# A change to a kernel

A Trainium2 kernel in raw Bass. Each change is traced through the code before it is run; then its result is given, and at the end why.

## The inputs

From the reference program:

~~~python
D_MODEL = 1024
BATCH = 1
SEQ = 256
DEPTH = 2
CTX_LEN = 256
GRID_W = 64
DIFF_HEADS = 4
DIFF_HD = 64
DIFF_VD = 2 * DIFF_HD
MLA_HEADS = 8
MLA_NOPE = 64
MLA_ROPE = 32
MLA_VD = 64
MLA_Q_RANK = 384
MLA_KV_RANK = 256
FOURIER_GROUPS = 4
FOURIER_GROUP_DIM = 128
N_BRANCHES = 3
D_FF = 2816
Q_BLOCK = 128
ROPE_BASE = 10000.0
RMS_EPS = 1e-6
N_MOD = 9
DIFF_Q_W = DIFF_HEADS * 2 * DIFF_HD
DIFF_V_W = DIFF_HEADS * DIFF_VD
FOURIER_W = FOURIER_GROUPS * FOURIER_GROUP_DIM
MLA_OUT_W = MLA_HEADS * MLA_VD
IN_SIZES = (DIFF_Q_W, DIFF_Q_W, DIFF_V_W, MLA_Q_RANK, MLA_KV_RANK, MLA_ROPE, FOURIER_W, N_BRANCHES * D_MODEL)
IN_WIDTH = sum(IN_SIZES)
kernel_name = 'hybrid_diff_mla_fourier_macaron_dit'
_drawn_inputs = setup_inputs
def setup_inputs(seed: int = 0) -> dict:
    key = jax.random.key(seed)
    ks = jax.random.split(key, 24)
    def nrm(k, shape, s):
        return jax.random.normal(k, shape, jnp.float32) * s
    def gain(k, shape):
        return 1.0 + 0.02 * jax.random.normal(k, shape, jnp.float32)
    return {
        'x': nrm(ks[0], (BATCH, SEQ, D_MODEL), 1.0),
        'c': nrm(ks[1], (BATCH, D_MODEL), 1.0),
        'ctx': nrm(ks[2], (BATCH, CTX_LEN, D_MODEL), 1.0),
        'c_ctx': nrm(ks[3], (D_MODEL,), 1.0),
        'ada_w': nrm(ks[4], (DEPTH, D_MODEL, N_MOD * D_MODEL), 0.5 * D_MODEL ** -0.5),
        'ada_b': nrm(ks[5], (DEPTH, N_MOD * D_MODEL), 0.02),
        'norm_g': gain(ks[6], (DEPTH, 3, D_MODEL)),
        'ffn_w_in': nrm(ks[7], (DEPTH, 2, D_MODEL, 2 * D_FF), D_MODEL ** -0.5),
        'ffn_w_out': nrm(ks[8], (DEPTH, 2, D_FF, D_MODEL), D_FF ** -0.5),
        'w_in': nrm(ks[9], (DEPTH, D_MODEL, IN_WIDTH), D_MODEL ** -0.5),
        'diff_lambda': nrm(ks[10], (DEPTH, 4, DIFF_HD), 0.1),
        'diff_subln_g': gain(ks[11], (DEPTH, DIFF_VD)),
        'mla_q_norm_g': gain(ks[12], (DEPTH, MLA_Q_RANK)),
        'mla_w_uq': nrm(ks[13], (DEPTH, MLA_Q_RANK, MLA_HEADS * (MLA_NOPE + MLA_ROPE)), MLA_Q_RANK ** -0.5),
        'mla_kv_norm_g': gain(ks[14], (DEPTH, MLA_KV_RANK)),
        'mla_w_ukv': nrm(ks[15], (DEPTH, MLA_KV_RANK, MLA_HEADS * (MLA_NOPE + MLA_VD)), MLA_KV_RANK ** -0.5),
        'w_branch_diff': nrm(ks[16], (DEPTH, DIFF_V_W, D_MODEL), DIFF_V_W ** -0.5),
        'w_branch_mla': nrm(ks[17], (DEPTH, MLA_OUT_W, D_MODEL), MLA_OUT_W ** -0.5),
        'w_branch_fourier': nrm(ks[18], (DEPTH, FOURIER_W, D_MODEL), FOURIER_W ** -0.5),
        'w_out': nrm(ks[19], (DEPTH, D_MODEL, D_MODEL), D_MODEL ** -0.5),
        'final_norm_g': gain(ks[20], (D_MODEL,)),
    }
def setup_inputs(seed=0):
    import zlib
    import numpy as np
    out = dict(_drawn_inputs(seed))
    spreads = {}
    factors = {'norm_g': 6.937,
     'diff_lambda': 8.0,
     'diff_subln_g': 8.0,
     'mla_q_norm_g': 8.0,
     'mla_w_uq': 2.765,
     'mla_kv_norm_g': 8.0,
     'final_norm_g': 2.957}
    for name, (base, spread) in spreads.items():
        noise = np.random.default_rng([zlib.crc32(name.encode()), seed]).standard_normal(out[name].shape)
        drawn = base * np.exp(spread * noise) if base else spread * noise
        out[name] = __import__('jax').numpy.asarray(drawn.astype(out[name].dtype))
    for name, factor in factors.items():
        out[name] = (out[name] * factor).astype(out[name].dtype)
    return out
~~~

## The kernel

This version passes the check below. Parts that the changes do not touch are left out, as marked.

~~~python
import math
from contextlib import ExitStack, nullcontext
import concourse.bass as bass
from concourse import mybir
import numpy as np
F32 = mybir.dt.float32
F32R = mybir.dt.float32r
ACT = mybir.ActivationFunctionType
ALU = mybir.AluOpType
AX_X = mybir.AxisListType.X
ds = bass.ds
P = 128
D_MODEL, SEQ, CTX_LEN, DEPTH, GRID_W = 1024, 256, 256, 2, 64
TOK = CTX_LEN + SEQ
# ... lines 15 to 18 left out
DIFF_HEADS, DIFF_HD = 4, 64
MLA_HEADS, MLA_NOPE, MLA_ROPE, MLA_VD = 8, 64, 32, 64
MLA_QD = MLA_NOPE + MLA_ROPE
Q_RANK, KV_RANK = 384, 256
QC, KVC = Q_RANK // P, KV_RANK // P
# ... lines 24 to 36 left out
CTX, LAT = slice(0, CTX_LEN), slice(CTX_LEN, TOK)
S_X, S_C = 0, 1
# ... lines 39 to 45 stand in the diff
               "k23.0": "q01.0", "k23.1": "q01.1", "L2.1": "L1.1", "F0.0": "L2.0"}
FILLS = ["v0.1", "v1.0", "v1.1", "L0.0", "L0.1", "L1.0", "L1.1", "L2.0", "L2.1"]
FILL_EVERY = [2, 1]
DVE_LAM = 1 + DEPTH + 1
Y_TOTAL = DEPTH * (3 * DC + DIFF_HEADS + QC + KVC) + DC
def unit_plan():
# ... lines 52 to 55 left out
    def add(kind, n, w, counted=1):
        for _ in range(n):
# ... lines 58 to 76 left out
                c["d"] += DC
    for l in range(DEPTH):
# ... lines 79 to 85 stand in the diff
        c["g"] += DC * NB
        mark(("wout", l))
# ... lines 88 to 111 left out
def build(nc, A):
    M = MARKS
    with ExitStack() as ctx:
        def sb(name, shape, dt=F32):
            return ctx.enter_context(nc.sbuf_tensor(name, shape, dt))
        def sem(name):
            return ctx.enter_context(nc.semaphore(name))
# ... lines 119 to 124 left out
        R = sb("split_scratch", [P, 13312], F32R)
        S = sb("scratch", [P, 8192])
# ... lines 127 to 131 left out
        ident = sb("ident", [P, P])
# ... lines 133 to 147 left out
        eps = sb("eps", [P, 1])
        spare = sb("spare", [P, 1])
        sd = sb("norm_std", [P, 16])
# ... lines 151 to 164 stand in the diff
            return ap.rearrange(pat, **k)
        acc = SB[:, 1024:1536]
# ... lines 167 to 172 left out
        X = x[:].rearrange("p c n -> p (c n)")
        T = {("q", 0): 0, ("q", 1): 512, ("k", 0): 1024, ("k", 1): 1536,
             ("q", 2): 2048, ("q", 3): 2560, ("k", 2): 3072, ("k", 3): 3584}
        T = {k: X[:, a:a + 512] for k, a in T.items()}
# ... lines 177 to 189 stand in the diff
        DFT_C = v(SD[:, 1024:1536], "p (t n) -> p t n", t=2)
        DFT_S = v(SD[:, 1536:2048], "p (t n) -> p t n", t=2)
# ... lines 192 to 194 left out
        YDh, YDl = (v(R[:, a:a + 2048], "p (c n) -> p c n", c=4) for a in (0, 2048))
        MK = v(R[:, 4096:6144], "p (b z n) -> p b z n", b=2, z=2)
        MQ = v(R[:, 6144:8192], "p (b z n) -> p b z n", b=2, z=2)
        YFh, YFl = (v(R[:, a:a + 2048], "p (c n) -> p c n", c=4) for a in (4096, 6144))
        YMh, YMl = (v(R[:, a:a + 2048], "p (c n) -> p c n", c=4) for a in (8192, 10240))
        MG = v(S[:, 4096:8192], "p (m n) -> p m n", m=DC)
# ... lines 201 to 229 left out
        rb_used = sem("rb_used")
        y_ready = sem("y_ready")
        yhi_ready = sem("yhi_ready")
        ylo_ready = sem("ylo_ready")
# ... lines 234 to 237 left out
        evacuated = sem("evacuated")
# ... lines 239 to 242 left out
        krhi_ready = sem("krhi_ready")
        csq_ready = sem("csq_ready")
# ... lines 245 to 250 stand in the diff
        q_ready = sem("q_ready")
        qk_done = sem("qk_done")
        negmax_ready = sem("negmax_ready")
        exp_done = sem("exp_done")
        w_ready = sem("w_ready")
        tr_done = sem("tr_done")
        wt_ready = sem("wt_ready")
        pv_done = sem("pv_done")
        o_ready = sem("o_ready")
# ... lines 260 to 266 left out
        dve_chain = sem("dve_chain")
# ... lines 268 to 272 left out
        def width(both):
            return slice(0, TOK) if both else LAT
# ... lines 275 to 283 left out
        def att(l, n):
            return M[("pre", l, 1)]["u"] + n
        def fill_at(l, t):
            n, off = divmod(t, FILL_EVERY[l])
# ... lines 288 to 294 left out
        def item_list(l, heads):
            items, pairs = [], []
            for h in range(heads):
                for cols, nk in [(LAT, TOK)] + ([(CTX, CTX_LEN)] if l < DEPTH - 1 else []):
                    for t in range(2):
                        items.append((h, len(pairs), t, cols.start + t * P, nk))
                    pairs.append((h, cols, nk))
# ... lines 302 to 308 stand in the diff
            at = {k: 0 for k in KINDS}
            W = (1024, 1024)
            def load_units(u0, body):
                for j, (kind, w) in enumerate(body):
                    u, slot = u0 + j, (u0 + j) % RAW
                    if u >= RAW:
                        sp.wait_ge(split_ready, 2 * (u - RAW) + 2)
                    src = A[kind][at[kind]]
                    at[kind] += 1
                    if w[0] == w[1]:
                        dst = raw[:, slot, :, 0:w[0]]
                        src = src.rearrange("p (h n) -> p h n", h=2)
                    else:
                        dst = raw[:, slot].rearrange("p h n -> p (h n)")[:, 0:w[0] + w[1]]
                    sp.dma_start(dst, src).then_inc(raw_loaded[slot], 16)
            def load_ada(n):
                dst, loaded, _ = ada_home(n)
# ... lines 326 to 336 left out
            for dst, src in ((gains[:], A["norm_g"]),
# ... lines 338 to 340 left out
                sp.dma_start(dst, src).then_inc(consts_loaded, 16)
# ... lines 342 to 351 left out
            for l in range(DEPTH):
                load_ffn(l, 0)
                load_pair(l, 1, "proj")
# ... lines 355 to 367 stand in the diff
                sp.dma_start(x[:], saved).then_inc(x_back, 16)
                load_units(M[("merge", l)]["u"] + 6, [("merge", (1024, 512))] * (DC * NB - 6))
                load_units(M[("wout", l)]["u"], [("wout", (512, 512))] * DC)
                load_ffn(l, 1)
            sp.wait_ge(y_ready, Y_TOTAL)
            sp.dma_start(A["out"], out_y).then_inc(out_stored, 16)
# ... lines 374 to 380 stand in the diff
                pe.wait_ge(psum_free, FREE + q - 1 + i * per)
                return 2 * (q % 2)
            def product(out, wtile, hi, lo, first, last, m=P):
# ... lines 384 to 535 left out
            def tokens(u, b, k, hi, lo):
# ... lines 537 to 539 left out
                for t in (2 * b, 2 * b + 1):
                    rows = slice(t * P, (t + 1) * P)
# ... lines 542 to 555 left out
            def rotate(l, n):
                kind, h = ROPES[n]
                pe.wait_ge(evacuated, evac(l, f"{kind}{'01' if h < 2 else '23'}.{h % 2}"))
                if n >= 2:
                    pe.wait_ge(rot_used, len(ROPES) * l + n - 1)
# ... lines 561 to 567 stand in the diff
                ins.then_inc(tr_done, 1)
            def outputs(a, g, nk, rows, vcols):
                pe.wait_ge(wt_ready, a + 1)
                pe.wait_ge(o_ready, g)
                for kc in range(nk // P):
                    ins = nc.tensor.matmul(ps[rows, B_O, 0:256], Vt[:, kc, vcols], WT[:, g % 2, kc, :],
                                           start=(kc == 0), stop=(kc == nk // P - 1))
                ins.then_inc(pv_done, 1)
            def diff_attention(l):
                items, pairs = item_list(l, DIFF_HEADS)
                a0, g0 = done["item"], done["pair"]
                def scores(t):
                    h, g, _, col, nk = items[t]
                    if t == 0 or items[t - 1][0] != h:
                        pe.wait_ge(q_ready, done["head"] + h + 1)
                    if t >= 2:
                        pe.wait_ge(exp_done, a0 + t - 1)
                    b = 2 + 2 * (t % 2)
                    if t < 2:
                        pe.wait_ge(evacuated, evac(l, "q23.1" if t else "k01.1"))
                    q_hi, q_lo = Qh[:, h, col:col + P], Ql[:, h, col:col + P]
                    k_hi, k_lo = Kh[:, h, 0:nk], Kl[:, h, 0:nk]
                    for n, (q_, k_) in enumerate(((q_hi, k_hi), (q_lo, k_hi), (q_hi, k_lo))):
                        for m in range(2):
                            rows = slice(64 * m, 64 * m + 64)
                            ins = nc.tensor.matmul(ps[:, b + m, 0:nk], q_[rows], k_[rows],
                                                   start=(n == 0), stop=(n == 2), tile_position=(64 * m, 0))
                    ins.then_inc(qk_done, 1)
# ... lines 596 to 599 left out
                for t in range(len(items) + 3):
                    if t + 1 < len(items):
                        scores(t + 1)
# ... lines 603 to 608 stand in the diff
                        pe.wait_ge(evacuated, evac(l, f"v{h // 2}.1"))
                        outputs(a0 + t - 3, g0 + g, nk, slice(0, P), slice(h * P, (h + 1) * P))
                    if fill_at(l, t) is not None:
                        piece(l, fill_at(l, t))
# ... lines 613 to 618 stand in the diff
                pe.wait_ge(cacc_ready, 3 * (l + 1))
                means([(accKV, both, KV_RANK), (accQ, cols, Q_RANK)], B_LST)
                piece(l, "F0.0")
                done["norm"] += 1
                pe.wait_ge(rstd_ready, done["norm"])
# ... lines 624 to 626 left out
                pe.wait_ge(osq_ready, DIFF_HEADS * (l + 1))
                means([(Osq[:, h, :], cols, 2 * DIFF_HD) for h in range(DIFF_HEADS)], B_DST)
                piece(l, "F1.0")
                done["norm"] += 1
                pe.wait_ge(rstd_ready, done["norm"])
                pe.wait_ge(o_ready, done["pair"])
# ... lines 633 to 662 stand in the diff
                    h, g, _, col, nk = items[t]
# ... lines 664 to 691 stand in the diff
                pe.wait_ge(tables_loaded, 32 * (l + 1))
                jobs = [(g, cols) for g in range(FG) for cols, _ in streams(both)]
                k0 = done["four"]
# ... lines 695 to 780 left out
        def _(act):
            done = dict(norm=0, nt=0, y=0, item=0, pair=0, four=0, chain=0)
            def link(ins):
                done["chain"] += 1
                ins.then_inc(act_chain, 1)
                act.wait_ge(act_chain, done["chain"])
            def round_half(u, h, i=0, per=0, n=1):
                if u + i * per >= len(UNITS):
                    return
                w = UNITS[u + i * per][1][h]
                if h == 0:
                    act.wait_ge(raw_loaded[u % RAW], 16 * (u // RAW + 1) + i * (16 * per // RAW))
                if 2 * u + h >= 4:
                    act.wait_ge(half_used, 2 * u + h - 3 + i * (2 * per))
                nc.scalar.copy(wh[:, u % 2, h, 0:w], raw[:, u % RAW, h, 0:w]).then_inc(hi_ready, 1)
            def round_unit(u, i=0, per=0, n=1):
                for h in range(2):
                    round_half(u, h, i, per, n)
            def used(u, h, i=0, per=0):
                act.wait_ge(half_used, 2 * u + h + 1 + i * (2 * per))
# ... lines 801 to 860 left out
            def down(m, cols, final):
# ... lines 862 to 864 left out
                for first, n in ([(0, 1), (4, 1)] if end else [(0, DC // 4)]):
                    for i in range(n):
                        for j in range(first, first + 4):
                            u, q, d = m["u"] + j, m["q"] + j, m["d"] + j
                            round_unit(u + 2, i, 4, n)
                            if final:
                                act.wait_ge(psum_free, FREE + q + 1 + i * 4)
# ... lines 872 to 884 stand in the diff
                if g >= 2:
# ... lines 886 to 899 stand in the diff
                if b == 0:
# ... lines 901 to 903 left out
                nc.scalar.copy(Vt[:, 2 * b:2 * b + 2, 256 * n:256 * n + 256],
                               ps[:, b, :].rearrange("p (t n) -> p t n", t=2)).then_inc(evacuated, 1)
            def round_qk(l, n):
# ... lines 907 to 909 left out
                nc.scalar.copy((Qh if kind == "q" else Kh)[:, h, cols], T[kind, h][:, cols]).then_inc(qhi_ready, 1)
# ... lines 911 to 932 left out
            def diff_attention(l):
                items, pairs = item_list(l, DIFF_HEADS)
                a0, g0 = done["item"], done["pair"]
                for t in range(len(items) + 3):
# ... lines 937 to 943 stand in the diff
                        h, g, tq, _, nk = items[t - 2]
                        copy_transposed(a0 + t - 2, g0 + g, tq, nk)
# ... lines 946 to 948 left out
            def between(l):
# ... lines 950 to 953 left out
                def hi(dst, src, c):
                    act.wait_ge(y_ready, done["y"] + 1)
                    nc.scalar.copy(dst[:, c], src[:, c]).then_inc(yhi_ready, 1)
# ... lines 957 to 963 stand in the diff
                act.wait_ge(kr_ready, l + 1)
                for b in range(2):
                    nc.scalar.copy(MK[64:MLA_QD, b, 0, :], kr[64:MLA_QD, :]).then_inc(krhi_ready, 1)
# ... lines 967 to 1016 stand in the diff
            ada_stage(0)
            act.wait_ge(x_loaded, 16)
            for c in range(DC):
                act.wait_ge(acc_ready, FREE + c - 1)
# ... lines 1021 to 1023 left out
            act.wait_ge(dve_chain, DVE_LAM)
# ... lines 1025 to 1028 left out
            for l in range(DEPTH):
# ... lines 1030 to 1053 left out
                round_qk(l, 6)
                round_qk(l, 7)
# ... lines 1056 to 1064 stand in the diff
                for t in range(len(jobs) + 1):
                    if t < len(jobs):
# ... lines 1067 to 1071 left out
                    if t >= 1:
                        g, sc_ = jobs[t - 1]
                        act.wait_ge(yf_done, k0 + t)
                        nc.scalar.copy(YFh[:, g, sc_], ps[:, 6 + (t - 1) % 2, 0:SEQ]).then_inc(yf_hi, 1)
# ... lines 1076 to 1096 left out
            def link(ins):
                done["chain"] += 1
                ins.then_inc(pool_chain, 1)
                pool.wait_ge(pool_chain, done["chain"])
# ... lines 1101 to 1150 left out
        def _(dve):
            done = dict(norm=0, group=0, chunk=0, item=0, pair=0, qhi=0, four=0, chain=0, y=0, nt=0)
            def link(ins):
                done["chain"] += 1
                ins.then_inc(dve_chain, 1)
                dve.wait_ge(dve_chain, done["chain"])
            def split_half(u, h, i=0, per=0, n=1):
                if u + i * per >= len(UNITS):
                    return
                w = UNITS[u + i * per][1][h]
                dve.wait_ge(hi_ready, 2 * u + h + 1 + i * (2 * per))
                nc.vector.tensor_tensor(wl[:, u % 2, h, 0:w], raw[:, u % RAW, h, 0:w],
                                        wh[:, u % 2, h, 0:w].bitcast(F32), ALU.subtract).then_inc(split_ready, 1)
            def split_unit(u, i=0, per=0, n=1):
                for h in range(2):
                    split_half(u, h, i, per, n)
            def used(u, h, i=0, per=0):
                dve.wait_ge(half_used, 2 * u + h + 1 + i * (2 * per))
# ... lines 1169 to 1232 left out
            def down(m, both, turned=None, back=None):
# ... lines 1234 to 1237 left out
                for first, n in ([(0, 1), (4, 1)] if end else [(0, DC // 4)]):
                    for i in range(n):
                        for j in range(first, first + 4):
# ... lines 1241 to 1246 left out
                            for st, s_ in streams(both):
                                g = ghalf[:, s_, c:c + 1] if isinstance(c, int) else ghalf[:, s_, ds(c, 1)]
                                xt = tile(x, c)[:, st]
                                ins = nc.vector.scalar_tensor_tensor(out=xt, in0=ps[:, 2 * (q % 2), st], scalar=g,
# ... lines 1251 to 1289 left out
            def rope(l, n):
                kind, h = ROPES[n]
                src, tmp = T[kind, h][:, LAT], Of[:, 3, 256 * (n % 2):256 * (n % 2) + 256]
# ... lines 1293 to 1295 left out
                nc.vector.tensor_tensor(src, src, tmp, ALU.add).then_inc(rot_used, 1)
            def low_qk(l, n):
                kind, h = ROPES[n]
                hi, lo = (Qh, Ql) if kind == "q" else (Kh, Kl)
# ... lines 1300 to 1302 left out
                ins = nc.vector.tensor_tensor(lo[:, h, cols], T[kind, h][:, cols], hi[:, h, cols].bitcast(F32),
# ... lines 1304 to 1331 stand in the diff
            def after(l, name):
                if name is None:
# ... lines 1334 to 1339 left out
            def diff_attention(l):
                items, pairs = item_list(l, DIFF_HEADS)
                a0, g0 = done["item"], done["pair"]
# ... lines 1343 to 1349 stand in the diff
                    if t >= 3 and items[t - 3][2] == 1:
                        h, g = items[t - 3][:2]
                        take_output(g0 + g, Of[:, h, pairs[g][1]], slice(0, P))
# ... lines 1353 to 1358 left out
            def between(l):
                cols, all_ = width(l < DEPTH - 1), slice(0, TOK)
                nt = (cols.stop - cols.start) // P
                def scale(chunk, gain, c, bank):
                    nc.vector.scalar_tensor_tensor(out=chunk[:, c], in0=chunk[:, c], scalar=gain, in1=ps[:, bank, c],
                                                   op0=ALU.mult, op1=ALU.mult).then_inc(y_ready, 1)
                    done["y"] += 1
                def row_ready():
                    dve.wait_ge(rb_ready, done["group"] + 1)
                    done["group"] += 1
                def low(dst, hi, n, c):
                    dve.wait_ge(yhi_ready, done["chunk"] + 1)
                    nc.vector.tensor_tensor(dst[:, c], CQ[:, n, c], hi[:, c].bitcast(F32), ALU.subtract
                                            ).then_inc(ylo_ready, 1)
                    done["chunk"] += 1
                used(att(l, A_L + 2), 1)
                dve.wait_ge(cacc_ready, 3 * (l + 1))
# ... lines 1376 to 1382 stand in the diff
                                            ALU.subtract)
                g_q, g_kv = gq[:, l * QC:(l + 1) * QC], gkv[:, l * KVC:(l + 1) * KVC]
# ... lines 1385 to 1387 left out
                dve.drain().then_inc(rb_used, 1)
                row_ready()
                scale(CQ[:, 0, :], g_q[:, 0:1], cols, B_Q)
                low(CKl[:, 0, :], CKh[:, 0, :], QC, all_)
                scale(CQ[:, 1, :], g_q[:, 1:2], cols, B_Q)
# ... lines 1393 to 1452 stand in the diff
                                    ).then_inc(setup_ready, 1)
# ... lines 1454 to 1470 left out
            for l in range(DEPTH):
# ... lines 1472 to 1500 left out
                between(l)
# ... lines 1502 to 1508 stand in the diff
                    done["four"] += 1
                    dve.wait_ge(yf_hi, done["four"])
                    nc.vector.tensor_tensor(YFl[:, g, sc_], ps[:, 6 + t % 2, 0:SEQ], YFh[:, g, sc_].bitcast(F32),
                                            ALU.subtract).then_inc(yf_ready, 1)
                m = M[("merge", l)]
                for i in range(2):
                    for j in range(12):
# ... lines 1516 to 1522 left out
                        dst = tile(MG, mm)[:, cols]
# ... lines 1524 to 1578 left out
    return dict(rope_d=rope_d, rope_m=rope_m, rot_d=rotation(P, DIFF_HD, 0),
                dft=dft)
# ... lines 1581 to 1628 left out
def kernel(**inputs):
# ... lines 1630 to 1632 left out
    I = {k: _np.asarray(v_) for k, v_ in inputs.items()}
# ... lines 1634 to 1645 left out
    A = {k[3:]: nc.dram_tensor(k, v_.shape, F32, kind="ExternalInput").ap() for k, v_ in arrays.items()}
    A["out"] = nc.dram_tensor("out", (P, DC, SEQ), F32, kind="ExternalOutput").ap()
# ... lines 1648 to 1651 left out
~~~

## The check

Each version is built for the chip and then run in the instruction-level simulator with its race detector on. The run must end, and the outputs must be finite and agree with the reference within bounds. A version can fail by a data race, a semaphore race, a deadlock, NaN or inf, wrong values, a read of memory that it has not written, or a refusal by the build. The simulator fills memory that was never written with NaN and refuses most reads of bytes that still belong to an earlier tile.

## Change 1, to the kernel above

~~~diff
--- before.py
+++ after.py
@@ -39,7 +39,8 @@
 FREE = 2
 FREE_NX = 4
 ROPES = [("q", 0), ("k", 0), ("q", 1), ("k", 1), ("q", 2), ("q", 3), ("k", 2), ("k", 3)]
-A_Q23, A_K23, A_V, A_L, A_F, A_KVV, A_UK = 2, 3, 4, 6, 9, 11, 13
+A_Q23, A_K23, A_V, A_L, A_F, A_KVV = 2, 3, 4, 6, 9, 12
+A_UK = [11, *range(14, 21)]
 EVACS = ["q01.0", "q01.1", "k01.0", "k01.1", "q23.0", "q23.1", "k23.0", "k23.1", "v0.0", "v0.1", "v1.0", "v1.1",
          "L0.0", "L0.1", "L1.0", "L1.1", "L2.0", "F0.0", "F0.1", "F1.0", "F1.1", "kvv0.0", "kvv0.1", "kvv1.0", "kvv1.1"]
 BANK_BEFORE = {**{n: EVACS[i - 2] for i, n in enumerate(EVACS) if i >= 8 and n != "F0.1"},
@@ -79,7 +80,8 @@
         ffn(l, 0)
         mark(("pre", l, 1))
         for kind, n, w in (("proj", 8, (1024, 1024)), ("kr", 1, (1024, 1024)), ("proj", 2, (1024, 1024)),
-                           ("kvv", 2, (256, 256)), ("uk", MLA_HEADS, (QC * P, KVC * P))):
+                           ("uk", 1, (QC * P, KVC * P)), ("kvv", 2, (256, 256)),
+                           ("uk", MLA_HEADS - 1, (QC * P, KVC * P))):
             add(kind, n, w, 0)
         mark(("merge", l))
         add("merge", DC * NB, (1024, 512))
@@ -151,14 +153,14 @@
         rs = sb("norm_rstd", [P, 16])
         nlam = sb("neg_lambda", [P, DEPTH])
         lamp = sb("lambda_parts", [P, DEPTH, 2])
-        mx = sb("score_max", [P, 2, 2])
-        nm = sb("score_negmax", [P, 2, 2])
-        sm = sb("prob_sum", [P, 2, 2])
-        rr = sb("prob_rsum", [P, 2, 2])
+        nm = sb("score_negmax", [P, 4, 2])
+        sm = sb("prob_sum", [P, 8, 2])
+        rr = sb("prob_rsum", [P, 8, 2])
         ps = ctx.enter_context(nc.psum_tensor("ps", [P, 8, 512], F32))
         B_RB2, B_ADA, B_ST, B_RB = 4, 5, 6, 7
         B_TR, B_O, B_S = 6, 7, 2
         B_LST, B_DST, B_KV, B_Q = 3, 2, 4, 5
+        B_Y = 0, 1, 4, 5
         saved = nc.dram_tensor("x_saved", (P, DC, TOK), F32, kind="Internal").ap()
         SA, SB, SC, SD = (S[:, 2048 * k:2048 * (k + 1)] for k in range(4))
         def v(ap, pat, **k):
@@ -177,13 +179,14 @@
         CQ = v(X[:, 0:2560], "p (c n) -> p c n", c=5)
         accQ, accKV, sq_tmp = X[:, 2560:3072], X[:, 3072:3584], X[:, 3584:4096]
         kr = X[0:MLA_QD, 3584:4096]
-        YM = v(X[:, 0:2048], "p (c n) -> p c n", c=4)
+        YT = v(X[:, 0:2048], "p (t n) -> p t n", t=4)
         DFT_D = X[:, 2048:2304]
-        Pm = v(X[:, 2560:3584], "p (b n) -> p b n", b=2)
+        Pm = v(X[:, 2560:4096], "p (b n) -> p b n", b=3)
         Vt = v(SA, "p (t n) -> p t n", t=4)
         Pd = v(SB, "p (b m n) -> p b m n", b=2, m=2)
         Ff = v(SB, "p (g n) -> p g n", g=4)
         WT = v(SC, "p (b k n) -> p b k n", b=2, k=4)
+        WT4 = v(SC, "p (b k n) -> p b k n", b=4, k=4)
         Osq = v(SC, "p (h n) -> p h n", h=4)
         Of = v(SD, "p (h n) -> p h n", h=4)
         AB = v(SD[:, 0:1024], "p (b t n) -> p b t n", b=2, t=2)
@@ -245,6 +248,7 @@
         cacc_ready = sem("cacc_ready")
         osq_ready = sem("osq_ready")
         ydlo_ready = sem("ydlo_ready")
+        turned_back = sem("turned_back")
         ymhi_ready = sem("ymhi_ready")
         ymlo_ready = sem("ymlo_ready")
         qhi_ready = sem("qhi_ready")
@@ -302,7 +306,7 @@
             return items, pairs
         def mla_fill(l, t):
             per = len(item_list(l, 1)[0])
-            h, off = divmod(t + 1, per)
+            h, off = divmod(t + 2, per)
             return h + 1 if t >= 0 and off == 0 and h + 1 < MLA_HEADS else None
         @block.sync
         def _(sp):
@@ -355,13 +359,13 @@
                 load_units(att(l, A_Q23), [("proj", W)] * 2)
                 sp.wait_ge(psum_free, FREE + M[("pre", l, 1)]["q"])
                 sp.dma_start(saved, x[:]).then_inc(x_saved, 16)
-                load_units(att(l, A_V), [("proj", W)] * 4 + [("kr", W)] + [("proj", W)] * 2 + [("kvv", (256, 256))] * 2
-                           + [("uk", (QC * P,) * 2)] * 4)
+                load_units(att(l, A_V), [("proj", W)] * 4 + [("kr", W)] + [("proj", W)] * 2 + [("uk", (QC * P,) * 2)]
+                           + [("kvv", (256, 256))] * 2 + [("uk", (QC * P,) * 2)] * 3)
                 sp.wait_ge(ylo_ready, FREE_NX + chunks_before(l) + QC + KVC)
                 sp.dma_start(DFT_D, A["dft"][:, 0:256]).then_inc(tables_loaded, 16)
                 sp.wait_ge(ydlo_ready, DIFF_HEADS * (l + 1))
                 sp.dma_start(SD[:, 1024:2048], A["dft"][:, 256:1280]).then_inc(tables_loaded, 16)
-                load_units(att(l, A_UK + 4), [("uk", (QC * P,) * 2)] * 4)
+                load_units(att(l, A_UK[4]), [("uk", (QC * P,) * 2)] * 4)
                 load_units(M[("merge", l)]["u"], [("merge", (1024, 512))] * 6)
                 sp.wait_ge(ymlo_ready, 4 * (l + 1))
                 sp.wait_ge(ab_done, fourier_jobs(l))
@@ -374,7 +378,7 @@
             sp.wait_ge(out_stored, 16)
         @block.tensor
         def _(pe):
-            done = dict(norm=0, group=0, chunk=0, item=0, pair=0, head=0, four=0)
+            done = dict(norm=0, group=0, chunk=0, item=0, pair=0, head=0, four=0, weights=0)
             def half(u, h, i=0, per=0):
                 pe.wait_ge(split_ready, 2 * u + h + 1 + i * (2 * per))
             def pair_free(q, i=0, per=0):
@@ -561,7 +565,6 @@
                 nc.tensor.matmul(ps[:, (B_TR, B_O)[n % 2], 0:SEQ], ROT_D[:], T[kind, h][:, LAT], start=True, stop=True
                                  ).then_inc(rot_done, 1)
             def transposes(a, nk, src):
-                pe.wait_ge(w_ready, a + 1)
                 pe.wait_ge(wt_ready, a)
                 for kc in range(nk // P):
                     ins = nc.tensor.transpose(ps[:, B_TR, kc * P:(kc + 1) * P], src[:, kc * P:(kc + 1) * P], ident[:])
@@ -603,6 +606,7 @@
                     if t == 2:
                         pe.wait_ge(rot_used, len(ROPES) * (l + 1))
                     if 0 <= t - 2 < len(items):
+                        pe.wait_ge(w_ready, done["weights"] + t - 1)
                         transposes(a0 + t - 2, items[t - 2][4], Pd[:, t % 2, 0])
                     if t >= 3 and items[t - 3][2] == 1:
                         h, g, _, _, nk = items[t - 3]
@@ -613,6 +617,7 @@
                 done["item"] += len(items)
                 done["pair"] += len(pairs)
                 done["head"] += DIFF_HEADS
+                done["weights"] += len(items)
             def between(l):
                 cols, both = width(l < DEPTH - 1), slice(0, TOK)
                 nt = (cols.stop - cols.start) // P
@@ -633,30 +638,27 @@
                 row(B_TR, 0, cols)
                 row(B_O, nt, cols)
                 piece(l, "F1.1")
-                pe.wait_ge(ylo_ready, FREE_NX + done["chunk"] + KVC)
-                piece(l, "kvv0.0")
-                piece(l, "kvv0.1")
+                done["chunk"] += KVC + QC
+                pe.wait_ge(ylo_ready, FREE_NX + done["chunk"])
+                mla_head(l, 0)
                 row(B_TR, 2 * nt, cols)
                 row(B_O, 3 * nt, cols)
-                piece(l, "kvv1.0")
-                piece(l, "kvv1.1")
-                done["chunk"] += KVC + QC
-                pe.wait_ge(ylo_ready, FREE_NX + done["chunk"])
+                for name in ("kvv0.0", "kvv0.1", "kvv1.0", "kvv1.1"):
+                    piece(l, name)
             def mla_head(l, i):
-                u, b = att(l, A_UK + i), 4 * (i % 2)
+                u, b = att(l, A_UK[i]), 0 if i else B_KV
                 if i >= 2:
-                    pe.wait_ge(q_ready, done["head"] + i - 1)
-                elif i == 1:
-                    pe.wait_ge(rb_used, FREE + done["group"] - DIFF_HEADS)
+                    pe.wait_ge(q_ready, done["head"] + i)
+                elif i == 0:
+                    pe.wait_ge(rb_used, FREE + done["group"] - 2)
                 for h, cols, k, hi, lo in ((0, width(l < DEPTH - 1), QC, CNh, CNl), (1, slice(0, TOK), KVC, CKh, CKl)):
-                    if i == 0:
+                    if i == 1:
                         pe.wait_ge(evacuated, evac(l, f"kvv1.{h}"))
                     half(u, h)
                     feature_tile(u, h, ps[:, b + h, cols], 0, k, True, True, hi, lo, cols).then_inc(half_used, 1)
             def mla_attention(l):
                 items, pairs = item_list(l, MLA_HEADS)
                 a0, g0 = done["item"], done["pair"]
-                mla_head(l, 0)
                 mla_head(l, 1)
                 pe.wait_ge(rb_used, FREE + done["group"])
                 def scores(t):
@@ -664,28 +666,45 @@
                     b = h % 2
                     if t == 0 or items[t - 1][0] != h:
                         pe.wait_ge(q_ready, done["head"] + h + 1)
-                    pe.wait_ge(exp_done, a0 + t - 1)
+                    if t >= 3:
+                        pe.wait_ge(exp_done, a0 + t - 2)
                     q_hi, q_lo = (MQ[0:MLA_QD, b, z, col:col + P] for z in range(2))
                     k_hi, k_lo = (MK[0:MLA_QD, b, z, 0:nk] for z in range(2))
-                    out = ps[:, B_S + t % 2, 0:nk]
+                    out = ps[:, B_S + t % 3, 0:nk]
                     nc.tensor.matmul(out, q_hi, k_hi, start=True, stop=False)
                     nc.tensor.matmul(out, q_lo, k_hi, start=False, stop=False)
                     nc.tensor.matmul(out, q_hi, k_lo, start=False, stop=True).then_inc(qk_done, 1)
+                def token_outputs(t):
+                    h, _, _, _, nk = items[t]
+                    pe.wait_ge(wt_ready, a0 + t + 1)
+                    if t >= 8:
+                        pe.wait_ge(o_ready, done["pair"] + t - 7)
+                    for kc in range(nk // P):
+                        ins = nc.tensor.matmul(ps[:, B_O, 64 * (t % 8):64 * (t % 8) + 64], WT4[:, t % 4, kc, :],
+                                               Vt[:, kc, h * MLA_VD:(h + 1) * MLA_VD],
+                                               start=(kc == 0), stop=(kc == nk // P - 1))
+                    ins.then_inc(pv_done, 1)
                 scores(0)
+                scores(1)
                 for t in range(len(items) + 3):
-                    if t + 1 < len(items):
-                        scores(t + 1)
+                    if t + 2 < len(items):
+                        scores(t + 2)
                     if 0 <= t - 2 < len(items):
-                        transposes(a0 + t - 2, items[t - 2][4], Pm[:, t % 2])
-                    if t >= 3 and items[t - 3][2] == 1:
-                        h, g, _, _, nk = items[t - 3]
-                        outputs(a0 + t - 3, g0 + g, nk, slice(64 * (h % 2), 64 * (h % 2) + 64),
-                                slice(h * MLA_VD, (h + 1) * MLA_VD))
+                        pe.wait_ge(exp_done, a0 + t - 1)
+                        transposes(a0 + t - 2, items[t - 2][4], Pm[:, (t - 2) % 3])
+                    if t >= 3:
+                        token_outputs(t - 3)
                     if mla_fill(l, t) is not None:
                         mla_head(l, mla_fill(l, t))
                 done["item"] += len(items)
-                done["pair"] += len(pairs)
+                done["pair"] += len(items)
                 done["head"] += MLA_HEADS
+                cols = width(l < DEPTH - 1)
+                for c in range(4):
+                    pe.wait_ge(o_ready, done["pair"] - (3 - c) * 2 * len(item_list(l, 1)[0]))
+                    for tk in range(cols.start, cols.stop, P):
+                        ins = nc.tensor.transpose(ps[:, B_Y[c], tk:tk + P], YT[:, tk // P, c * P:(c + 1) * P], ident[:])
+                    ins.then_inc(turned_back, 1)
             def fourier(l):
                 both = l < DEPTH - 1
                 pe.wait_ge(o_ready, done["pair"])
@@ -872,13 +891,13 @@
                                 act.wait_ge(acc_ready, FREE + d - 1 + i * 4)
                                 nc.scalar.activation(sq[:, j % 2, cols], tile(x, i * 4 + j)[:, cols], ACT.Square
                                                      ).then_inc(sq_ready, 1)
-            def scores_exp(a, banks, dst, scale, nk):
+            def scores_exp(a, banks, dst, nk, tr):
                 act.wait_ge(negmax_ready, a + 1)
-                if a >= 2:
-                    act.wait_ge(tr_done, a - 1)
+                if tr:
+                    act.wait_ge(tr_done, tr)
                 for m, bank in enumerate(banks):
-                    ins = nc.scalar.activation(dst[m][:, 0:nk], ps[:, bank, 0:nk], ACT.Exp, bias=nm[:, a % 2, m:m + 1],
-                                               scale=scale, accum_out=sm[:, a % 2, m:m + 1])
+                    ins = nc.scalar.activation(dst[m][:, 0:nk], ps[:, bank, 0:nk], ACT.Exp, bias=nm[:, a % 4, m:m + 1],
+                                               scale=1.0, accum_out=sm[:, a % 8, m:m + 1])
                 ins.then_inc(exp_done, 1)
             def copy_transposed(a, g, t, nk):
                 act.wait_ge(tr_done, a + 1)
@@ -886,14 +905,15 @@
                     act.wait_ge(pv_done, g - 1)
                 nc.scalar.copy(WT[:, g % 2, 0:nk // P, t * P:(t + 1) * P],
                                ps[:, B_TR, 0:nk].rearrange("p (k n) -> p k n", n=P)).then_inc(wt_ready, 1)
-            def take(l, name, dst, cols, bank):
+            def take(l, name, dst, cols, bank, scale=1.0):
                 kind, h = name.split(".")
                 used(att(l, {"q01": 0, "k01": 1, "q23": A_Q23, "k23": A_K23, "F0": A_F, "F1": A_F + 1}[kind]), int(h))
-                nc.scalar.copy(dst, ps[:, bank, cols]).then_inc(evacuated, 1)
+                nc.scalar.activation(dst, ps[:, bank, cols], ACT.Copy, scale=scale).then_inc(evacuated, 1)
             def take_qk(l, kind, h):
                 cols = slice(0, TOK) if kind == "k" else width(l < DEPTH - 1)
                 bank = 4 + h % 2 if kind == "q" and h >= 2 else 2 + h if kind == "k" and h < 2 else h % 2
-                take(l, f"{kind}{'01' if h < 2 else '23'}.{h % 2}", T[kind, h][:, cols], cols, bank)
+                take(l, f"{kind}{'01' if h < 2 else '23'}.{h % 2}", T[kind, h][:, cols], cols, bank,
+                     DIFF_HD ** -0.5 if kind == "q" else 1.0)
             def take_values(l, name):
                 n, b = int(name[-3]), int(name[-1])
                 u, first = (att(l, A_V + n), 4 * l + n) if name[0] == "v" else (att(l, A_KVV + n), 4 * l + 2 + n)
@@ -937,7 +957,7 @@
                     if t < len(items):
                         h, g, _, col, nk = items[t]
                         b = 2 + 2 * (t % 2)
-                        scores_exp(a0 + t, (b, b + 1), [Pd[:, t % 2, m] for m in range(2)], DIFF_HD ** -0.5, nk)
+                        scores_exp(a0 + t, (b, b + 1), [Pd[:, t % 2, m] for m in range(2)], nk, max(a0 + t - 1, 0))
                     if t == len(items):
                         table(ACT.Sqrt)
                     if 0 <= t - 2 < len(items):
@@ -957,7 +977,7 @@
                     done["y"] += 1
                 std((TOK + cols.stop - cols.start) // P, B_LST)
                 take_f(0, 0)
-                round_half(att(l, A_KVV), 0)
+                round_half(att(l, A_UK[0]), 0)
                 act.wait_ge(o_ready, done["pair"])
                 for h in range(DIFF_HEADS):
                     nc.scalar.activation(Osq[:, h, cols], Of[:, h, cols], ACT.Square).then_inc(osq_ready, 1)
@@ -967,50 +987,54 @@
                 for c in range(KVC):
                     hi(CKh[:, c, :], CQ[:, QC + c, :], all_)
                 take_f(0, 1)
-                round_half(att(l, A_KVV), 1)
+                round_half(att(l, A_UK[0]), 1)
                 for c in range(QC):
                     hi(CNh[:, c, :], CQ[:, c, :], cols)
                 take_f(1, 0)
-                round_half(att(l, A_KVV + 1), 0)
+                round_half(att(l, A_KVV), 0)
                 std(DIFF_HEADS * nt, B_DST)
                 table(ACT.Exp)
                 for h in range(2):
                     hi(YDh[:, h, :], Of[:, h, :], cols)
                 take_f(1, 1)
-                round_half(att(l, A_KVV + 1), 1)
+                round_half(att(l, A_KVV), 1)
+                for h in range(2, 4):
+                    hi(YDh[:, h, :], Of[:, h, :], cols)
+                mla_qk(l, 0)
                 take_values(l, "kvv0.0")
                 take_values(l, "kvv0.1")
-                round_unit(att(l, A_UK))
-                for h in range(2, 4):
-                    hi(YDh[:, h, :], Of[:, h, :], cols)
+                round_unit(att(l, A_UK[1]))
                 take_values(l, "kvv1.0")
                 take_values(l, "kvv1.1")
-                round_unit(att(l, A_UK + 1))
+                round_unit(att(l, A_UK[2]))
             def mla_qk(l, h):
                 cols = width(l < DEPTH - 1)
-                u, b = att(l, A_UK + h), 4 * (h % 2)
+                u, b = att(l, A_UK[h]), 0 if h else B_KV
                 if h >= 2:
                     act.wait_ge(qk_done, done["item"] + (h - 1) * len(item_list(l, 1)[0]))
                 act.wait_ge(mq_ready, MLA_HEADS * l + h + 1)
-                nc.scalar.copy(MQ[0:MLA_QD, h % 2, 0, cols], ps[0:MLA_QD, b, cols])
+                nc.scalar.activation(MQ[0:MLA_QD, h % 2, 0, cols], ps[0:MLA_QD, b, cols], ACT.Copy, scale=MLA_QD ** -0.5)
                 used(u, 1)
                 nc.scalar.copy(MK[0:64, h % 2, 0, :], ps[0:64, b + 1, :]).then_inc(qhi_ready, 1)
                 round_unit(u + 2)
             def mla_attention(l):
                 items, pairs = item_list(l, MLA_HEADS)
                 a0, g0 = done["item"], done["pair"]
-                mla_qk(l, 0)
                 mla_qk(l, 1)
                 for t in range(len(items) + 2):
                     if t < len(items):
-                        scores_exp(a0 + t, (B_S + t % 2,), [Pm[:, t % 2]], MLA_QD ** -0.5, items[t][4])
-                    if mla_fill(l, t - 1) is not None:
-                        mla_qk(l, mla_fill(l, t - 1))
+                        scores_exp(a0 + t, (B_S + t % 3,), [Pm[:, t % 3]], items[t][4], a0 + t - 2 if t >= 3 else 0)
                     if t >= 2:
-                        h, g, tq, _, nk = items[t - 2]
-                        copy_transposed(a0 + t - 2, g0 + g, tq, nk)
+                        act.wait_ge(tr_done, a0 + t - 1)
+                        if t >= 6:
+                            act.wait_ge(pv_done, done["pair"] + t - 5)
+                        nk = items[t - 2][4]
+                        nc.scalar.copy(WT4[:, (t - 2) % 4, 0:nk // P, :],
+                                       ps[:, B_TR, 0:nk].rearrange("p (k n) -> p k n", n=P)).then_inc(wt_ready, 1)
+                    if mla_fill(l, t - 2) is not None:
+                        mla_qk(l, mla_fill(l, t - 2))
                 done["item"] += len(items)
-                done["pair"] += len(pairs)
+                done["pair"] += len(items)
             act.wait_ge(c_loaded, 16)
             act.wait_ge(dve_chain, 1)
             nc.scalar.activation(cz[:, :, 0:2], vec[:], ACT.Silu).then_inc(setup_ready, 1)
@@ -1056,9 +1080,9 @@
                 diff_attention(l)
                 between(l)
                 mla_attention(l)
-                act.wait_ge(o_ready, done["pair"])
                 for c in range(4):
-                    nc.scalar.copy(YMh[:, c, cols], YM[:, c, cols]).then_inc(ymhi_ready, 1)
+                    act.wait_ge(turned_back, 4 * l + c + 1)
+                    nc.scalar.copy(YMh[:, c, cols], ps[:, B_Y[c], cols]).then_inc(ymhi_ready, 1)
                 act.wait_ge(ydlo_ready, DIFF_HEADS * (l + 1))
                 k0 = done["four"]
                 jobs = [(g, sc_) for g in range(FG) for sc_, _ in streams(both)]
@@ -1304,28 +1328,21 @@
                                               ALU.subtract)
                 if kind == "k":
                     ins.then_inc(q_ready, 1)
-            def negmax(a, banks, scale, nk):
+            def negmax(a, banks, nk):
                 dve.wait_ge(qk_done, a + 1)
                 n = len(banks)
                 src = ps[:, banks[0], 0:nk] if n == 1 else ps[:, banks[0]:banks[0] + 2, 0:nk]
-                link(nc.vector.reduce_max(mx[:, a % 2, 0:n], src, AX_X))
-                nc.vector.tensor_scalar(nm[:, a % 2, 0:n], mx[:, a % 2, 0:n], -scale, None, ALU.mult
+                nc.vector.tensor_reduce(nm[:, a % 4, 0:n], src, axis=AX_X, op=ALU.max, negate=True
                                         ).then_inc(negmax_ready, 1)
             def diff_weights(a, l, t, nk):
                 dve.wait_ge(exp_done, a + 1)
                 b = a % 2
-                link(nc.vector.reciprocal(rr[:, b, :], sm[:, b, :]))
+                link(nc.vector.reciprocal(rr[:, b, :], sm[:, a % 8, :]))
                 link(nc.vector.tensor_scalar(rr[:, b, 1:2], rr[:, b, 1:2], nlam[:, l:l + 1], None, ALU.mult))
                 p0, p1 = Pd[:, t % 2, 0, 0:nk], Pd[:, t % 2, 1, 0:nk]
                 link(nc.vector.tensor_scalar(p1, p1, rr[:, b, 1:2], None, ALU.mult))
                 nc.vector.scalar_tensor_tensor(out=p0, in0=p0, scalar=rr[:, b, 0:1], in1=p1, op0=ALU.mult, op1=ALU.add
                                                ).then_inc(w_ready, 1)
-            def mla_weights(a, t, nk):
-                dve.wait_ge(exp_done, a + 1)
-                b = a % 2
-                link(nc.vector.reciprocal(rr[:, b, 0:1], sm[:, b, 0:1]))
-                p = Pm[:, t % 2, 0:nk]
-                nc.vector.tensor_scalar(p, p, rr[:, b, 0:1], None, ALU.mult).then_inc(w_ready, 1)
             def take_output(g, dst, rows):
                 dve.wait_ge(pv_done, g + 1)
                 nc.vector.tensor_copy(dst, ps[rows, B_O, 0:256]).then_inc(o_ready, 1)
@@ -1343,7 +1360,7 @@
                 for t in range(len(items) + 3):
                     if t < len(items):
                         b = 2 + 2 * (t % 2)
-                        negmax(a0 + t, (b, b + 1), DIFF_HD ** -0.5, items[t][4])
+                        negmax(a0 + t, (b, b + 1), items[t][4])
                     if 1 <= t <= len(items):
                         diff_weights(a0 + t - 1, l, t - 1, items[t - 1][4])
                     after(l, fill_at(l, t - 1))
@@ -1376,7 +1393,7 @@
                 nc.vector.tensor_copy(kr[64:MLA_QD, CTX], ps[64:MLA_QD, 1, CTX])
                 rope_rows(kr[64:MLA_QD, LAT], ps[64:MLA_QD, 1, LAT], ps[MLA_QD:P, 1, LAT]).then_inc(kr_ready, 1)
                 rstd((TOK + cols.stop - cols.start) // P)
-                split_half(att(l, A_KVV), 0)
+                split_half(att(l, A_UK[0]), 0)
                 for b in range(2):
                     dve.wait_ge(krhi_ready, 2 * l + b + 1)
                     nc.vector.tensor_tensor(MK[64:MLA_QD, b, 1, :], kr[64:MLA_QD, :], MK[64:MLA_QD, b, 0, :].bitcast(F32),
@@ -1393,60 +1410,69 @@
                 low(CKl[:, 1, :], CKh[:, 1, :], QC + 1, all_)
                 scale(CQ[:, 2, :], g_q[:, 2:3], cols, B_Q)
                 dve.drain().then_inc(rb_used, 1)
-                split_half(att(l, A_KVV), 1)
+                split_half(att(l, A_UK[0]), 1)
                 for c in range(QC):
                     low(CNl[:, c, :], CNh[:, c, :], c, cols)
                 rstd(DIFF_HEADS * nt)
-                split_half(att(l, A_KVV + 1), 0)
+                split_half(att(l, A_KVV), 0)
                 for h in range(DIFF_HEADS):
                     if h == 2:
-                        split_half(att(l, A_KVV + 1), 1)
-                        split_unit(att(l, A_UK))
+                        split_half(att(l, A_KVV), 1)
                     row_ready()
                     scale(Of[:, h, :], gsub[:, l:l + 1], cols, (B_TR, B_O)[h % 2])
                     dve.drain().then_inc(rb_used, 1)
                 done["chunk"] += DIFF_HEADS
-                split_unit(att(l, A_UK + 1))
+                mla_rope(l, 0)
+                mla_qk(l, 0)
+                split_unit(att(l, A_UK[1]))
+                split_unit(att(l, A_UK[2]))
             def mla_rope(l, h):
-                bank = ps[:, 4 * (h % 2), LAT]
-                used(att(l, A_UK + h), 0)
+                bank = ps[:, 0 if h else B_KV, LAT]
+                used(att(l, A_UK[h]), 0)
                 rope_rows(bank[64:MLA_QD], bank[64:MLA_QD], bank[MLA_QD:P]).then_inc(mq_ready, 1)
             def mla_qk(l, h):
                 cols = width(l < DEPTH - 1)
-                j, b = h % 2, 4 * (h % 2)
+                j, b = h % 2, 0 if h else B_KV
                 done["qhi"] += 1
                 dve.wait_ge(qhi_ready, done["qhi"])
-                nc.vector.tensor_tensor(MQ[0:MLA_QD, j, 1, cols], ps[0:MLA_QD, b, cols],
-                                        MQ[0:MLA_QD, j, 0, cols].bitcast(F32), ALU.subtract)
+                nc.vector.scalar_tensor_tensor(out=MQ[0:MLA_QD, j, 1, cols], in0=ps[0:MLA_QD, b, cols],
+                                               scalar=MLA_QD ** -0.5, in1=MQ[0:MLA_QD, j, 0, cols].bitcast(F32),
+                                               op0=ALU.mult, op1=ALU.subtract)
                 nc.vector.tensor_tensor(MK[0:64, j, 1, :], ps[0:64, b + 1, :], MK[0:64, j, 0, :].bitcast(F32),
                                         ALU.subtract).then_inc(q_ready, 1)
-                split_unit(att(l, A_UK + h + 2))
+                split_unit(att(l, A_UK[h]) + 2)
             def mla_attention(l):
                 items, pairs = item_list(l, MLA_HEADS)
                 a0, g0 = done["item"], done["pair"]
-                for h in range(2):
-                    mla_rope(l, h)
-                    mla_qk(l, h)
-                for t in range(len(items) + 3):
-                    head = mla_fill(l, t - 1)
+                mla_rope(l, 1)
+                mla_qk(l, 1)
+                inverted = []
+                for t in range(len(items) + 4):
                     if t < len(items):
-                        negmax(a0 + t, (B_S + t % 2,), MLA_QD ** -0.5, items[t][4])
-                    if head is not None:
-                        mla_rope(l, head)
+                        negmax(a0 + t, (B_S + t % 3,), items[t][4])
                     if 1 <= t <= len(items):
-                        mla_weights(a0 + t - 1, t - 1, items[t - 1][4])
-                    if t >= 3 and items[t - 3][2] == 1:
-                        h, g = items[t - 3][:2]
-                        rows = slice(64 * (h % 2), 64 * (h % 2) + 64)
-                        take_output(g0 + g, YM[rows, h // 2, pairs[g][1]], rows)
-                    if head is not None:
-                        mla_qk(l, head)
+                        dve.wait_ge(exp_done, a0 + t)
+                        b = (a0 + t - 1) % 8
+                        nc.vector.reciprocal(rr[:, b, 0:1], sm[:, b, 0:1]).then_inc(dve_chain, 1)
+                        done["chain"] += 1
+                        inverted.append(done["chain"])
+                    if t >= 4:
+                        h, _, _, col, _ = items[t - 4]
+                        dve.wait_ge(dve_chain, inverted[t - 4])
+                        dve.wait_ge(pv_done, done["pair"] + t - 3)
+                        nc.vector.tensor_scalar(YT[:, col // P, h * MLA_VD:(h + 1) * MLA_VD],
+                                                ps[:, B_O, 64 * ((t - 4) % 8):64 * ((t - 4) % 8) + 64],
+                                                rr[:, (a0 + t - 4) % 8, 0:1], None, ALU.mult).then_inc(o_ready, 1)
+                    if mla_fill(l, t - 1) is not None:
+                        mla_rope(l, mla_fill(l, t - 1))
+                    if mla_fill(l, t - 2) is not None:
+                        mla_qk(l, mla_fill(l, t - 2))
                 done["item"] += len(items)
-                done["pair"] += len(pairs)
+                done["pair"] += len(items)
             link(nc.vector.memset(cz[:], 0.0))
             nc.vector.memset(rs[:], 0.0).then_inc(psum_free, FREE)
             nc.vector.memset(nm[:], 0.0).then_inc(h_ready, FREE)
-            nc.vector.memset(mx[:], 0.0).then_inc(rb_used, FREE)
+            nc.vector.memset(sm[:], 0.0).then_inc(rb_used, FREE)
             nc.vector.memset(nlam[:], 0.0).then_inc(merge_ready, FREE)
             dve.wait_ge(acc_ready, FREE)
             nc.vector.tensor_reduce(pick[:], ident[:].rearrange("p (j c) -> p c j", j=4)[:, 0:2, :], axis=AX_X, op=ALU.add
@@ -1502,7 +1528,7 @@
                 mla_attention(l)
                 for c in range(4):
                     dve.wait_ge(ymhi_ready, 4 * l + c + 1)
-                    nc.vector.tensor_tensor(YMl[:, c, cols], YM[:, c, cols], YMh[:, c, cols].bitcast(F32),
+                    nc.vector.tensor_tensor(YMl[:, c, cols], ps[:, B_Y[c], cols], YMh[:, c, cols].bitcast(F32),
                                             ALU.subtract).then_inc(ymlo_ready, 1)
                 jobs = [(g, sc_) for g in range(FG) for sc_, _ in streams(both)]
                 for t, (g, sc_) in enumerate(jobs):
~~~

### Trace

1. Hunks, in diff order.
 - `A_KVV = 12`, `A_UK = [11, 14..20]`; the unit plan places one uk before kvv.
 - `mx` is dropped; `nm` has 4 slots, `sm` and `rr` 8. `B_Y = 0,1,4,5`. `YT` replaces `YM` in X[0:2048], `Pm` gets a third buffer X[3584:4096], and `WT4` views SC.
 - New semaphore `turned_back`; `mla_fill` uses `t + 2`; SP load lists are reordered.
 - PE: the `w_ready` wait moves to the diff loop; `between` runs `mla_head(l, 0)` in banks 4/5; later heads use banks 0/1; scores rotate over banks 2, 3, 4, two items ahead; `token_outputs` uses eight 64-column slots of bank 7; final transposes go to `B_Y`.
 - ACT: q scale is folded into copies; MLA head fill comes after the `WT4` copy; YM is copied from PSUM.
 - DVE: one negated max; the reciprocal is applied to the output after the matmul; rope and qk are at fills t-1 and t-2; YMl comes from PSUM.

2. Unit numbers. The plan gives proj 0..7, kr 8, proj 9 and 10, uk 11, kvv 12 and 13, uk 14..20. SP's second list starts at 4 and covers 4..16; `A_UK[4]` = 17 covers 17..20. These agree.
 - Rounding on ACT runs 11.0, 11.1, 12.0, 12.1, 13 (`round_unit(u + 2)` with u = 11), 14, 15, then 16 from head 1. DVE splits in the same order, using `split_unit(att(l, A_UK[h]) + 2)`.
 - Unit 13 half 0 needs `half_used` 23, which is unit 11 half 0, used by `mla_head(l, 0)`. Closed.

3. Does the earlier `mla_head(l, 0)` overwrite banks 4/5 while scale rows are there? It waits `rb_used` at `FREE + group - 2`. By then `between` has issued four rows (KV, Q, two diff heads), so the wait covers KV and Q. It also follows `ylo_ready` for all five chunks. Rows 2 and 3 come after it on PE and need nothing from ACT's `mla_qk(l, 0)`. Closed.

4. Does `Pm[2]` overwrite `kr`? ACT's own `krhi` copies come earlier on its queue, and DVE waited for their `krhi_ready` before its `MK` low subtract. DVE's `MK` low subtract precedes the negmax whose `negmax_ready` the exp waits for. `YT` over `CQ` is written by DVE after a `pv_done` that PE gives behind its wait for the `ylo_ready` of the `low` reads, and those waited for `yhi_ready`, so ACT's reads are finished too. Closed.

5. Slots of `nm`, `sm`, `rr`. Item t's negmax follows `scores(t)`, which waits for exp of item t-3, so the slot of t-4 is free. The reciprocal of t-8 precedes negmax t on DVE, and the exp waits for that negmax, so `sm` is safe. The `rr` read waits `dve_chain` at `inverted[t - 4]`, and `done["chain"]` counts that increment. Closed.

6. Scaling. Q is scaled in ACT's Copy, and DVE's low part computes `ps * MLA_QD ** -0.5 - hi`, so hi + lo is the scaled q. Diff q is scaled before rope, which is linear. The negated max now carries no scale, matching `scale=1.0`. Values agree.

7. Output layout. `token_outputs` gives [tokens, 64] into `YT[:, col // P, h * 64...]`. Transposing block c yields features 128c..128c+127, hence heads 2c and 2c+1. The wait for c = 0 at layer 0 is 32 - 24 = 8 items, heads 0 and 1. Correct. Final use of bank 4 follows the wait for every exp. Closed.

8. Bank 7. PE at step T writes item T-3 after `wt_ready`, with `o_ready` required only `if t >= 8`. DVE at step T reads item T-4 from the same bank after `pv_done`. For items 0 and 1, PE may write slot 1 while DVE reads slot 0, and nothing printed orders them. The bytes differ, but the Trainium skill's PSUM page says that a TensorE write and a VectorE read of one bank and quadrant at once collide even on disjoint columns. This is a possible bank conflict, dependent on overlap and on whether the detector works by bank.

9. Head pipeline, layer 0. `item_list(0, 1)` gives per = 4. `mla_fill(0, 2)`: divmod(4, 4) = (1, 0), so head 2. PE issues `mla_head(0, 2)` at step 2. DVE ropes at step 3. ACT at step 4 first waits `tr_done` a0+3 (item 2, transposed in PE step 4), then runs `mla_qk`. The first score of head 2 is item 8, issued in PE step 6. There is room: no cycle here.

10. Head pipeline, layer 1. `l < DEPTH - 1` is false, so per = 2. `mla_fill(1, 0)`: divmod(2, 2) = (1, 0), so head 2 at PE step 0. Items 0,1 are head 0; 2,3 head 1; 4,5 head 2. Is there still room?
 - PE step 0: `scores(2)`, then `mla_head(l, 2)`, which waits for q_ready of heads 0 and 1. It passes.
 - DVE step 1: `mla_fill(l, 0)` makes `mla_rope(l, 2)`. Passes.
 - PE step 1: `scores(3)`; no transpose, since t - 2 = -1.
 - PE step 2: the first action is `scores(t + 2)` = `scores(4)`. Item 4 begins head 2, so it executes `pe.wait_ge(q_ready, done["head"] + h + 1)` with h = 2, needing head 2's increment.
 - That increment is at the end of DVE's `mla_qk(l, 2)`, run where `mla_fill(l, t - 2)` is 2, thus DVE step 2. It waits for `qhi_ready` from ACT's `mla_qk(l, 2)`.
 - ACT reaches that call at step 2 through `mla_fill(l, t - 2)`, but before it stands `if t >= 2: act.wait_ge(tr_done, a0 + t - 1)`, i.e. a0 + 1.
 - `tr_done` a0 + 1 is the transpose of MLA item 0. PE issues it when t - 2 = 0, in step 2, after `scores(4)`.

11. Can another increment break this? `tr_done` comes once per item from `transposes`; the earlier items have supplied exactly a0. `q_ready` comes four times from diff heads and once per MLA head, and PE's `done["head"]` advances by 4 and 8, so the target is exact. PE's queue reorders only weight loads, and its sequencer is stopped at a semaphore wait. In the removed order, ACT's `mla_qk` stood before `copy_transposed`, and PE, scoring one item ahead, issued `scores(4)` in step 3, after that transpose in step 2, so there was no circle. Here the circle is PE `scores(4)` → DVE `q_ready` → ACT `qhi_ready` → PE transpose of item 0, which lies behind `scores(4)`. It closes on every schedule.

12. Remaining places. `turned_back` targets are 4l + c + 1, matching four increments per layer. YMh/YMl reads of banks 0, 1, 4, 5 are ordered by `turned_back` and `ymhi_ready`; Fourier's banks for its first products stand in left-out lines.

13. Weighing. The bank 7 overlap of step 8 can arise already in layer 0, but depends on timing and on the detector's granularity. The wait cycle of step 10 in layer 1 is certain. The forecast is a deadlock at the first score of MLA head 2 in the second layer, with a bank conflict the chief alternative.

Verdict before the run: it deadlocks (chance of passing: 4 in 100).

### Result

The version failed with a data race.

~~~text
PsumBankConflict: PSUM bank conflict (core 0): DVE READ(ps) and the earlier PE WRITE(ps) both use PSUM bank 7, partitions 0-31, and nothing orders them: the earlier instruction is PE instruction #2780 and engine DVE is only synchronized with PE instructions through #2771.
Prior Instruction I-3790 :  PE Matmult out=[dt.float32@ps_set+3648:[[4096, 128], [1, 64]]] in=[dt.float32@scratch_set+1536:[[8192, 128], [1, 64]], dt.float32@scratch_set+4992:[[8192, 128], [1, 128]]] start_tensor_calc=False stop_tensor_calc=True tile_size=(128, 128) tile_position=(0, 0)  update:S[pv_done]++1
Current Instruction I-18007 : DVE TensorScalarPtr wait:S[pv_done]>=9 out=[dt.float32@x_res_set+1024:[[4096, 128], [1, 64]]] in=[dt.float32@ps_set+3584:[[4096, 128], [1, 64]], dt.float32@prob_rsum_set:[[16, 128], [1, 1]]] op0=AluOpType.mult reverse0=False op1=AluOpType.bypass reverse1=False apply_transpose=False is_tensor_scalar_addr=False is_scalar_tensor_tensor=False is_tensor_tensor_scan=False negate_second_output=False  update:S[o_ready]++1
~~~

## Trying a fix

Step 8 already found this fault. DVE's `TensorScalarPtr`, waiting `pv_done` >= 9, reads MLA item 0 at +3584 in bank 7; PE #2780 writes item 1 at +3648 there, while DVE is synchronized only through #2771. Steps 10 and 11 show a second fault to mend, the `scores(4)` wait cycle.

~~~diff
--- before.py
+++ after.py
@@ -678,8 +678,8 @@
                     h, _, _, _, nk = items[t]
                     pe.wait_ge(wt_ready, a0 + t + 1)
-                    if t >= 8:
-                        pe.wait_ge(o_ready, done["pair"] + t - 7)
+                    if t >= 2:
+                        pe.wait_ge(o_ready, done["pair"] + t - 1)
                     for kc in range(nk // P):
-                        ins = nc.tensor.matmul(ps[:, B_O, 64 * (t % 8):64 * (t % 8) + 64], WT4[:, t % 4, kc, :],
+                        ins = nc.tensor.matmul(ps[:, (B_O, B_Q)[t % 2], 64 * (t % 8):64 * (t % 8) + 64], WT4[:, t % 4, kc, :],
                                                Vt[:, kc, h * MLA_VD:(h + 1) * MLA_VD],
                                                start=(kc == 0), stop=(kc == nk // P - 1))
@@ -1025,4 +1025,6 @@
                     if t < len(items):
                         scores_exp(a0 + t, (B_S + t % 3,), [Pm[:, t % 3]], items[t][4], a0 + t - 2 if t >= 3 else 0)
+                    if mla_fill(l, t - 2) is not None:
+                        mla_qk(l, mla_fill(l, t - 2))
                     if t >= 2:
                         act.wait_ge(tr_done, a0 + t - 1)
@@ -1032,6 +1034,4 @@
                         nc.scalar.copy(WT4[:, (t - 2) % 4, 0:nk // P, :],
                                        ps[:, B_TR, 0:nk].rearrange("p (k n) -> p k n", n=P)).then_inc(wt_ready, 1)
-                    if mla_fill(l, t - 2) is not None:
-                        mla_qk(l, mla_fill(l, t - 2))
                 done["item"] += len(items)
                 done["pair"] += len(items)
@@ -1462,5 +1462,5 @@
                         dve.wait_ge(pv_done, done["pair"] + t - 3)
                         nc.vector.tensor_scalar(YT[:, col // P, h * MLA_VD:(h + 1) * MLA_VD],
-                                                ps[:, B_O, 64 * ((t - 4) % 8):64 * ((t - 4) % 8) + 64],
+                                                ps[:, (B_O, B_Q)[t % 2], 64 * ((t - 4) % 8):64 * ((t - 4) % 8) + 64],
                                                 rr[:, (a0 + t - 4) % 8, 0:1], None, ALU.mult).then_inc(o_ready, 1)
                     if mla_fill(l, t - 1) is not None:
~~~

Neighbouring items now use banks 7 and 5, and `o_ready` at `done["pair"] + t - 1` covers item t-2 before its bank is rewritten. Bank 5 is free once head 0's `q_ready` has come, and its `B_Y` use waits for every item. With ACT's `mla_qk` ahead of the transposed copy, head 2's `q_ready` no longer needs item 0's transpose. The chief remaining risk is Fourier's banks in left-out lines, over `B_Y`. Chance of passing: 77 in 100.

The patched version passed the check.

The run confirms that the patched version passes with its outputs in banks 7 and 5; it was not run on a chip. The patch cures the conflict. The `o_ready` wait now lets PE be two outputs ahead of DVE's reads instead of eight. The move of ACT's `mla_qk` ahead of the `WT4` copy answers steps 10 and 11, but no run tested that hunk alone, and none showed the deadlock.

## Why change 1 failed

The rule is that a PE write and a DVE read of one PSUM bank and partitions need an order between them, even at disjoint columns. The message reports such a pair, and its access patterns at +3584 and +3648 show the disjoint columns. Before the change, `outputs` had `pe.wait_ge(o_ready, g)` ahead of every write to `B_O`, so each earlier output had been taken.

The Trainium skill's PSUM page says that such accesses at once raise `PSUM_COLLISION` and mostly give the reader wrong data. A run on a chip can therefore go wrong whenever the two overlap in time; no chip run shows how often.

The trace in hindsight. Step 8 described this exact pair, items 0 and 1 in bank 7, but left it a "possible bank conflict, dependent on overlap and on whether the detector works by bank". Step 13 then ranked the deadlock above it. It was not checked that a race detector judges missing order, not simultaneous execution. `if t >= 8:` beside `pv_done` at `done["pair"] + t - 3` already showed that no order exists in the first layer, well before the second layer's circle.

Steps 10 and 11 still hold on recount. That deadlock was not seen in a run, because the check stopped earlier. The patched version does not have it: ACT's `mla_qk` for head 2 runs in step 2 before the `tr_done` wait. Up to its `qhi_ready` it waits only for the rope of DVE step 1, for `scores(1)` and, by `used(u, 1)`, for `mla_head(l, 2)` of PE step 0.

To carry over. When a change packs several pipelined matmul outputs into one PSUM bank by columns, check that each write is ordered, before or after, against every read that another engine makes of the same bank and partitions, its neighbours' columns included. A pair left unordered in an early layer can be reported before a certain deadlock in a later one is reached.
